# A change to a kernel

A Trainium2 kernel in raw Bass. Each change is traced through the code before it is run; then its result is given, and at the end why.

## The inputs

From the reference program:

~~~python
D_MODEL = 1024
BATCH = 1
SEQ = 256
DEPTH = 2
HEAD_DIM = 64
N_Q_HEADS = 8
N_KV_HEADS = 2
GQA_GROUP = N_Q_HEADS // N_KV_HEADS
ATTN_WIDTH = N_Q_HEADS * HEAD_DIM
KV_WIDTH = N_KV_HEADS * HEAD_DIM
QKV_COLS = ATTN_WIDTH + 2 * KV_WIDTH
CONV_WIDTH = D_MODEL - ATTN_WIDTH
IN_COLS = QKV_COLS + 3 * CONV_WIDTH
D_FF = 2752
BLOCK = 128
WINDOW = 128
N_BUCKETS = 32
MAX_DISTANCE = 128
GRID_W = 64
ROPE_THETA = 10000.0
SHORT_K = 3
HYENA_EMB = 33
HYENA_FILTER_WIDTH = 64
HYENA_MIN_DECAY = math.log(1e-2) / 0.3
HYENA_MAX_DECAY = math.log(1e-2) / 1.5
EPS = 1e-6
NEG_INF = -1e30
N_EVEN = (DEPTH + 1) // 2
N_ODD = DEPTH // 2
DEPTH_2 = 1
MEM_LEN = 256
LRU_WIDTH = 512
LRU_BLOCKS = 8
LRU_BLOCK = LRU_WIDTH // LRU_BLOCKS
CONV_WIDTH_2 = 4
LRU_C = 8.0
MLA_HEADS = 8
QK_NOPE = 64
QK_ROPE = 32
QK_HEAD = QK_NOPE + QK_ROPE
V_DIM = 64
Q_LORA = 256
KV_LORA = 128
MLA_WIDTH = MLA_HEADS * V_DIM
Q_BLOCK = 128
MIX_WIDTH = LRU_WIDTH + MLA_WIDTH
OFF_Y = LRU_WIDTH
MEM_HEADS = 4
def setup_inputs(seed=0):
    out = dict(first_inputs(seed))
    for name, value in second_inputs(seed + 1).items():
        if name != "x":
            out[name + "_2"] = value
    return out
def setup_inputs(seed=0):
    import zlib
    import numpy as np
    out = dict(_drawn_inputs(seed))
    spreads = {}
    factors = {'rel_table': 3.23,
     'norm_g': 3.282,
     'a_qk_g': 8.0,
     'a_sink': 8.0,
     'b_conv_b': 7.248,
     'c_qk_g': 8.0,
     'd_conv_b': 4.168,
     'd_f_b1': 4.389,
     'd_f_b2': 4.673,
     'd_f_b3': 3.906,
     'd_f_freq': 7.364,
     'lru_b_a_2': 64.0,
     'lru_b_i_2': 64.0,
     'q_a_norm_2': 2.679,
     'mla_q_norm_2': 3.827,
     'mla_k_norm_2': 2.885,
     'mem_attn_norm_2': 8.0,
     'mem_norm_2': 8.0,
     'mem_q_norm_2': 8.0,
     'mem_k_norm_2': 8.0,
     'ffn_conv_b_2': 64.0,
     'lru_conv_b_2': 3.65,
     'lru_out_norm_2': 4.334,
     'mla_out_norm_2': 4.944,
     'ffn_norm_2': 8.0}
    for name, (base, spread) in spreads.items():
        noise = np.random.default_rng([zlib.crc32(name.encode()), seed]).standard_normal(out[name].shape)
        drawn = base * np.exp(spread * noise) if base else spread * noise
        out[name] = __import__('jax').numpy.asarray(drawn.astype(out[name].dtype))
    for name, factor in factors.items():
        out[name] = (out[name] * factor).astype(out[name].dtype)
    return out
~~~

## The kernel

This version passes the check below. Parts that the changes do not touch are left out, as marked.

~~~python
import math
import numpy as np
import concourse.bass as bass
from concourse import mybir
ACT = mybir.ActivationFunctionType
ALU = mybir.AluOpType
AXX = mybir.AxisListType.X
F32 = mybir.dt.float32
F32R = mybir.dt.float32r
I32 = mybir.dt.int32
P = 128
S = 256
D = 1024
KD = D // P
HD = 64
NFF = 22
UNIT = 8 * P
# ... lines 18 to 21 left out
PARTS = 4
HEAD_MODS = 6
PADL, PADR = 3, 3
PW = S + PADL + PADR
NPROJ = 19
# ... lines 27 to 33 left out
    at, out = 0, {}
# ... lines 35 to 38 left out
PARAM, N_PARAM = columns([
# ... lines 40 to 46 left out
CONST, N_CONST = columns([
    ("ones", P), ("ident", P), ("ind2", 8 * 16), ("ind1", 8 * 16), ("indt", 8 * P), ("swap", P), ("swap96", P), ("krsel", P),
    ("cf", 2 * S), ("sf", 2 * S), ("ci", 2 * S), ("si", 2 * S), ("cos", S), ("sin", S)])
BIAS, N_BIAS = columns([("rel_table", 8), ("onehot", 512), ("mask", 512)])
FILTER, N_FILTER = columns([("z", S), ("w1", 64), ("w2", 64), ("w3", 64), ("w4", 1024), ("decay", 2 * 512)])
# ... lines 52 to 58 stand in the diff
    for f, (a, b, late) in enumerate([(HEAD_MODS, 20, 1), (22, 34, 1), (34, 46, 0), (46, 48, 2)]):
        n = b - a
        ffns[f] = {(k * (NFF - 1)) // n: a + k for k in range(n)}
        for c, i in ffns[f].items():
            for r in range(MOD_ROWS):
                h = 2 * c + late + r
                rows.setdefault((f, h // 2, h % 2), []).append((i, r))
# ... lines 66 to 72 stand in the diff
    items = [(("mod", i), ITEM) for i in range(HEAD_MODS)]
    units = []
# ... lines 75 to 82 left out
    def proj(name, n):
        for k in range(0, n, 3):
            items.append(((name, k // 3), min(3, n - k) * UNIT))
            if name == "win0" and k + 3 in WIN_MODS:
                items.append((("mod", WIN_MODS[k + 3]), ITEM))
        units.extend(((name, j), (name, j // 3), UNIT * (j % 3)) for j in range(n))
# ... lines 89 to 101 left out
WEIGHTS = [name for name, _ in ITEMS if name[0] != "mod"]
PLACE = {name: i for i, name in enumerate(WEIGHTS)}
# ... lines 104 to 111 stand in the diff
        return "pool"
    if name[0] in ("wout0", "wout1") and name[1] < 3:
# ... lines 114 to 122 left out
    def mark(self, family, *key, n=1):
        self.now[family] = self.now.get(family, 0) + n
        assert (family, key) not in self.found, (family, key)
        self.found[family, key] = self.now[family]
        return self.sem(family), n
    def at(self, family, *key):
        if self.known is not None:
            return self.sem(family), self.known[family, key]
        return self.sem(family), 1
def build(nc, stream, param_d, const_d, bias_d, filter_d, x_d, mem_d, pos_d, c_d, out_d, known):
    sig = Signals(nc, known)
    mark, at = sig.mark, sig.at
    def sb(name, cols, dt=F32):
        return nc.alloc_sbuf_tensor(name, [P, cols], dt)
    ring = sb("ring", RING * ITEM)
    WH = sb("WH", PARTS * UNIT, F32R)
    WL = sb("WL", PARTS * UNIT, F32R)
    par, con = sb("par", N_PARAM), sb("con", N_CONST)
    def chunks(name, n, dt=F32):
# ... lines 142 to 147 stand in the diff
    KF = kf_flat.rearrange("p (a f c) -> p a f c", a=2, f=2)
    MIX = mix_flat.rearrange("p (c t) -> p c t", t=S)
    PR = sb("PR", NPROJ * PW)[:, :].rearrange("p (c t) -> p c t", t=PW)
    pr_flat = PR.rearrange("p c t -> p (c t)")
    scr = sb("scr", 2 * ITEM)
    knorm, cond = sb("knorm", 8), sb("cond", D)
# ... lines 154 to 160 stand in the diff
    V = att[:, 2048:3072].rearrange("p (t n) -> p t n", t=2)
    small = sb("small", 25)
    rates = sb("rates", 48)
    tmp = chunks("tmp", 2)
    G32 = tmp[:, 1, :]
# ... lines 166 to 171 stand in the diff
    sc = scr[:, 0:1024].rearrange("p (a q k) -> p a q k", a=2, q=2)
# ... lines 173 to 176 left out
    def prm(name, i=0, n=1, rows=P):
        a = PARAM[name][0] + i
        return par[0:rows, a:a + n]
# ... lines 180 to 182 left out
    def bst(name, rows=P):
# ... lines 184 to 190 left out
    def slot(name):
# ... lines 192 to 202 left out
        last = {}
# ... lines 204 to 221 left out
    def part(which, u, k, m=P):
        return which[:, (u % PARTS) * UNIT + k * m:(u % PARTS) * UNIT + (k + 1) * m]
# ... lines 224 to 233 left out
    body = slice(PADL, PADL + S)
# ... lines 235 to 262 left out
    HEADS = {
# ... lines 264 to 278 left out
    def gqa_head(h):
        lo = HD * (h % 2)
        return dict(q=PR[lo:lo + HD, h // 2, body], k=PR[lo:lo + HD, 4 + h // 4, body],
                    v=[V[:, t, HD * (h // 4):HD * (h // 4) + HD] for t in range(2)])
    def mla_head(h):
        return dict(q=q96[h], k=k96[h], v=[V[:, t, 64 * h:64 * h + 64] for t in range(2)])
# ... lines 285 to 309 stand in the diff
    X1 = scr4(0)
# ... lines 311 to 324 left out
    def first_unit(name):
        return UNIT_AT[name, 0]
# ... lines 327 to 330 left out
    def norm_parts(key):
        return lambda k: ("norm_high", key, k), lambda k: ("norm_low", key, k)
    def att_read(a, c):
        return ("mixed" if a == "m" else "low_att"), a, c
    ROPE_ORDER = {"c": (4, 0, 5, 1, 2, 3), "mq": range(8), "mk": range(8)}
    CONV_BANK = (3, 2, 0, 3)
    with nc.Block() as block:
        @block.sync
        def _(sp):
            sp.dma_start(par[:, :], param_d).then_inc(*mark("par_in", n=16))
            sp.dma_start(cond[:, :], c_d.partition_broadcast(P)).then_inc(*mark("c_in", n=16))
            sp.dma_start(con[:, 0:2 * P], const_d[:, 0:2 * P]).then_inc(*mark("ones_in", n=16))
            for name, n in ITEMS:
                if name[0] == "mod":
                    i = name[1]
# ... lines 346 to 351 stand in the diff
                            sp.wait_ge(*at("low_conv", l, 3))
                    sp.dma_start(mod_slots[k], stream[ITEM_AT[name], :, 0:n]).then_inc(sig.sem(f"mod_landed{k}"), 16)
                else:
                    i = PLACE[name]
                    if i == RING - 1:
                        sp.wait_ge(*at("mod_read", HEAD_MODS - 1))
                    if i >= RING:
                        for w in item_read(WEIGHTS[i - RING]):
                            sp.wait_ge(*at(*w))
                    sp.dma_start(slot(name), stream[ITEM_AT[name], :, 0:n])\
                        .then_inc(sig.sem(f"slot_landed{i % RING}"), 16)
                if name == ("ffn", 0, 3):
                    sp.dma_start(con[:, 2 * P:N_CONST], const_d[:, 2 * P:N_CONST]).then_inc(*mark("con_in", n=16))
                if name == ("mod", 1):
                    sp.dma_start(X, x_d).then_inc(*mark("x_in", n=16))
                if name == ("ffn", 0, 2):
                    sp.wait_ge(*at("mod_read", 4))
                    sp.dma_start(kf_flat[0:32, 0:N_BIAS], bias_d).then_inc(*mark("bias_in", n=16))
                    sp.dma_start(posi, pos_d.partition_broadcast(P)).then_inc(*mark("pos_in", n=16))
# ... lines 371 to 378 stand in the diff
                if name == ("ffn", 2, 1):
                    sp.wait_ge(*at("mod_read", MODS_OF[2][0] - 1))
                    sp.dma_start(scr[:, 0:N_FILTER], filter_d).then_inc(*mark("filter_in", n=16))
                if name == ("wout2", 2):
                    sp.wait_ge(*at("lru_out", 3))
                    sp.dma_start(memt, mem_d).then_inc(*mark("mem_in", n=16))
            for m in range(KD):
                sp.wait_ge(*at("x_added", "ffn4", m))
                sp.dma_start(out_d[:, m, :], X[:, m, :]).then_inc(*mark("out_stored", m, n=16))
            sp.wait_ge(*at("out_stored", KD - 1))
        @block.tensor
        def _(pe):
            reader = {}
            def take(b, *who):
                if b in reader:
                    pe.wait_ge(*at(*reader[b]))
                reader[b] = who
# ... lines 396 to 411 left out
            def norm_follows(k):
                def between(j):
                    if j == 2:
                        take(6, "stat_root", k)
                    norm_sum_chunk(k, j - 2)
                return between
# ... lines 418 to 499 left out
            def filter_step(c):
# ... lines 501 to 520 left out
                if 16 <= c < 20:
                    a, f = (c - 16) // 2, c % 2
                    take(6 + f, "spectrum", a, f)
                    pe.wait_ge(*at("even_odd"))
                    for t in range(2):
# ... lines 526 to 561 stand in the diff
                r, n, o = N["rows"], len(N["src"]), N["base"]
                take(6, "head_root", k)
                pe.wait_ge(*at("head_squared", k))
                for j in range(n):
                    last = pe.matmul(bank[6][o:o + 16, 0:S], cst(N["ind"], 16 * j, 16, r), head_sq(k, j),
                                     start=(j == 0), stop=(j == n - 1))
                last.then_inc(*mark("head_sum", k))
            def head_spread(k):
                N = HEADS[k]
                r, o = N["rows"], N["base"]
                pe.wait_ge(*at("head_rstd", k))
                for j in range(len(N["src"])):
                    b = head_bank(k, j)
# ... lines 575 to 581 stand in the diff
                for i, j in enumerate(ROPE_ORDER[k]):
                    take(i % 4, "turned_sin", k, j)
# ... lines 584 to 590 stand in the diff
                    hd = A["heads"][h]
                    take(4 + h % 2, *(("scored", a, h) if A["sink"] else ("exped", a, h)))
                    for w in waits(h):
# ... lines 594 to 596 left out
                                         hd["k"], start=True, stop=True)
# ... lines 598 to 609 stand in the diff
                scores(1)
                for h in range(n):
# ... lines 612 to 614 left out
                    for t in range(2):
                        for u in range(2):
# ... lines 617 to 643 stand in the diff
                            pe.wait_ge(*at("z_ready"))
# ... lines 645 to 657 left out
                    def convolve(h):
                        if h == 0:
                            spectrum(1)
                        if 3 <= h < 7:
# ... lines 662 to 667 left out
                                                 cst("ci" if a2 == 0 else "si", f * S, S), start=(i == 0), stop=(i == 3))
# ... lines 669 to 675 stand in the diff
            w = slot(("lru", 0)).rearrange("p (d g c m) -> p d g c m", d=2, g=2, c=4)
            m = slot(("mla", 0))
# ... lines 678 to 747 left out
        def _(act):
            rstd_read, hstd_read = [], []
            sq_read, cursor = [], [0, 0]
            def split_to(last):
                while cursor[0] <= min(last, len(UNITS) - 1):
                    u = cursor[0]
                    act.wait_ge(*landed(UNITS[u][1]))
                    if u >= PARTS:
                        act.wait_ge(*at(*unit_used(u - PARTS)))
                    act.activation(part_all(WH, u), raw(u), ACT.Copy).then_inc(*mark("high", u))
                    cursor[0] += 1
            def load_table(func):
                act.activation(small[:, 24:25], prm("eps"), func).then_inc(*mark("table", cursor[1]))
                act.wait_ge(*at("table", cursor[1]))
                cursor[1] += 1
# ... lines 763 to 844 left out
            def filter_step(c):
# ... lines 846 to 861 left out
                if 17 <= c < 21:
                    a, f = (c - 17) // 2, (c - 17) % 2
                    act.wait_ge(*at("spectrum_sum", a, f))
                    act.activation(KF[:, a, f, :], bank[6 + f], ACT.Copy).then_inc(*mark("spectrum", a, f))
            def copies(name, dst, ahead=PARTS - 1, between=lambda j: None):
                n = PROJ[name]["n"]
                u0 = first_unit(name)
                split_to(u0)
                for j in range(n):
                    if j % 2 == 0:
                        act.wait_ge(*at("product", name, j))
# ... lines 873 to 878 stand in the diff
                for j in range(n - 1):
                    split_to(u0 + j + PARTS)
                    between(j)
            def splits_and_norm(name, n, k):
                load_table(ACT.Sqrt)
                begin_squares(k)
                per = KD // n
                waits = added(name)
                def between(j):
                    for c in range(per * (j - 1), per * j):
                        if c >= 0:
                            square(k, c, waits)
# ... lines 891 to 895 left out
            def head_squares(k, waits):
# ... lines 897 to 906 left out
            def head_root(k):
                o = HEADS[k]["base"]
# ... lines 909 to 915 stand in the diff
            def attention(a, between=lambda h: None):
                A = ATT[a]
                n = len(A["heads"])
                def exps(h):
# ... lines 920 to 925 left out
                    for t in range(2):
                        src = sc[:, h % 2, t, :] if A["sink"] else bank[4 + h % 2][:, t * S:(t + 1) * S]
                        last = act.activation(pr[:, h % 2, t, :], src, ACT.Exp, bias=small[:, 2 * (h % 2) + t:2 * (h % 2) + t + 1],
                                              scale=1.0 if A["sink"] else A["scale"],
                                              accum_out=small[:, 4 + 2 * (h % 2) + t:5 + 2 * (h % 2) + t])
                    last.then_inc(*mark("exped", a, h))
                def leave(h):
                    per = P // A["dv"]
# ... lines 934 to 941 stand in the diff
                        exps(h + 1)
# ... lines 943 to 954 left out
            for l in range(2):
# ... lines 956 to 958 left out
                name, a = f"win{l}", "ac"[l]
                def between(j):
                    if j == 6:
# ... lines 962 to 974 stand in the diff
            def between(j):
                if j == 3:
                    squares_pair("cq", lambda c: [("dve_copied", "win2", 1), ("act_copied", "win2", 0)],
                                 "ckv", lambda c: [("act_copied", "win2", 2)])
                if j == 5:
                    roots("cq", "ckv")
# ... lines 981 to 1034 left out
            def between(j):
                if j == 1:
                    squares("mem", lambda c: [("mem_in",)])
                if j == 4:
                    root("mem")
# ... lines 1040 to 1042 left out
            def between(j):
                if j == 0:
                    squares("memx", added("wout2"))
                if j == 3:
                    head_squares("memk", [("dve_copied", "wmk", 3), ("act_copied", "wmk", 2)])
# ... lines 1048 to 1065 left out
        def _(pool):
# ... lines 1067 to 1071 left out
            def pool_conv(o, t, src, first, taps, w, b, done):
                tap = lambda k: src[:, first + k:first + k + S]
                ins = pool.tensor_scalar(o, tap(0), w(0), b, ALU.mult, ALU.add)
                for k in range(1, taps):
                    step(ins)
                    step(pool.tensor_scalar(t, tap(k), w(k), None, ALU.mult))
                    ins = pool.tensor_tensor(o, o, t, ALU.add)
# ... lines 1079 to 1111 left out
                        step(pool.tensor_tensor(h, h, LRU[1]["I"][:, c, :], ALU.add))
# ... lines 1113 to 1119 left out
        def _(dve):
            steps, cursor = [0], [0]
            def link(ins):
                steps[0] += 1
                ins.then_inc(*mark("dve_step", steps[0]))
                dve.wait_ge(*at("dve_step", steps[0]))
            def split_to(last):
                while cursor[0] <= min(last, len(UNITS) - 1):
                    u = cursor[0]
                    if low_engine(u) == "dve":
                        dve.wait_ge(*at("high", u))
                        dve.tensor_tensor(part_all(WL, u), raw(u), part_all(WH, u).bitcast(F32), ALU.subtract)\
                            .then_inc(*mark("low_dve", u))
                    cursor[0] += 1
# ... lines 1134 to 1159 left out
                    dve.scalar_tensor_tensor(o, N["src"][:, c, :], N["gain"][:, c:c + 1], norm_rstd(k),
                                             ALU.mult, ALU.mult).then_inc(*mark(*scaled(k, c)))
# ... lines 1162 to 1196 left out
            def add_x(stage, m, src, gate):
                if gate is None:
                    ins = dve.tensor_tensor(X[:, m, :], src, X[:, m, :], ALU.add)
                else:
                    ins = dve.scalar_tensor_tensor(X[:, m, :], src, gate[:, m:m + 1], X[:, m, :], ALU.mult, ALU.add)
                ins.then_inc(*mark("x_added", stage, m))
            def conv(o, src, first, taps, w, b, last=None):
                tap = lambda k: src[:, first + k:first + k + S]
                link(dve.tensor_scalar(o, tap(0), w(0), b, ALU.mult, ALU.add))
                for k in range(1, taps):
                    ins = dve.scalar_tensor_tensor(o, tap(k), w(k), o, ALU.mult, ALU.add)
                    if k < taps - 1 or last is None:
                        link(ins)
                    else:
                        ins.then_inc(*mark(*last))
            def ffn(f):
# ... lines 1213 to 1252 left out
                gate = None
                if f < 4:
                    dve.wait_ge(*at("ada_gate", f // 2, 2 * (f % 2)))
                    gate = adav[:, 3 * (f // 2) + 2 * (f % 2), 1, :]
# ... lines 1257 to 1290 left out
            def filter_step(c):
# ... lines 1292 to 1299 left out
                if 8 <= c < 12:
                    a, t = (c - 8) // 2, c % 2
                    dve.wait_ge(*at("filter", a, t))
                    ins = dve.tensor_tensor(h_dec[:, a, t, :], bank[6 + t], fst("decay", 512 * t, 512), ALU.mult)
# ... lines 1304 to 1315 left out
            def copies(name, dst, ahead=PARTS - 1, between=lambda j: None):
                n = PROJ[name]["n"]
                u0 = first_unit(name)
                split_to(u0)
                for j in range(n):
                    if j % 2 == 1:
                        dve.wait_ge(*at("product", name, j))
                        dve.tensor_copy(dst(j), src_of(name, j)).then_inc(*mark("dve_copied", name, j))
                    split_to(min(u0 + j + PARTS, u0 + n - 1 + ahead))
                    between(j)
            def resid(name, gate, between=lambda m: None):
                u0, per = first_unit(name), PROJ[name]["per"]
                split_to(u0 + PARTS - 1)
                for m in range(KD):
                    dve.wait_ge(*at("product", name, m))
                    add_x(name, m, bank[m % 4][:, 0:S], gate)
                    if m < KD - 1 and m % per == per - 1:
# ... lines 1333 to 1346 stand in the diff
                    dve.wait_ge(*at("head_spread", k, j | 1))
                    dve.scalar_tensor_tensor(s, s, N["gain"][j], head_bank(k, j)[0:N["rows"], (j % 2) * S:(j % 2 + 1) * S],
                                             ALU.mult, ALU.mult).then_inc(*mark("head_normed", k, j))
            def rope(k):
                cos, sin, _, r = ROPES[k]
                order = ROPE_ORDER[k]
# ... lines 1353 to 1365 left out
            def attention(a, between=lambda h: None):
                A = ATT[a]
                n = len(A["heads"])
                per = P // A["dv"]
                def neg(h):
                    return small[:, 2 * (h % 2):2 * (h % 2) + 2]
                def maxima(h):
# ... lines 1373 to 1376 left out
                    if A["sink"]:
                        for t in range(2):
                            ins = dve.scalar_tensor_tensor(sc[:, h % 2, t, :], bank[4 + h % 2][:, t * S:(t + 1) * S], A["scale"],
# ... lines 1380 to 1383 left out
                        ins = dve.tensor_scalar(neg(h), mx, prm("sink", h), -1.0, ALU.max, ALU.mult)
                    else:
                        link(dve.tensor_reduce(mx, bank[4 + h % 2].rearrange("p (q k) -> p q k", q=2), AXX, ALU.max))
                        ins = dve.tensor_scalar(neg(h), mx, -A["scale"], None, ALU.mult)
                    ins.then_inc(*mark("negmax", a, h))
                def low(c):
# ... lines 1390 to 1396 stand in the diff
                    if h + 1 < n:
# ... lines 1398 to 1420 left out
            for l in range(2):
                if l == 0:
                    norm_parts_of(("sub", 0, 0))
                else:
                    norm(("sub", 1, 0))
                ffn(2 * l)
# ... lines 1427 to 1458 stand in the diff
                        c = (j - 7) % 4
                        o = (MIX[:, 4 + c, :], X1[:, c, :], VH[:, c, :])[(j - 7) // 4]
                        conv(o, PR[:, j, :], PADL - 1, 3, lambda k: prm("dconv_w", 12 * k + j - 7), prm("dconv_b", j - 7))
                    def between(j):
                        if j == 10:
                            head_inverse("c")
                        if j == 12:
                            head_scale("c")
                        if j >= 12:
                            short_conv(j - 1)
                        if j >= 16:
                            z_mul(j - 16)
# ... lines 1471 to 1476 left out
                    def convolved(h):
                        if h < 2:
                            dve.wait_ge(*at("z_spectrum", h))
                            zc, zs = bank[2 * h], bank[2 * h + 1]
                            kc, ks = KF[:, 0, h, :], KF[:, 1, h, :]
# ... lines 1482 to 1505 left out
            def between(j):
                if j == 7:
                    for k in ("cq", "ckv"):
                        norm(k)
                if 5 <= j < 9:
                    c = j - 5
                    dve.wait_ge(*at(*copied("win2", 4 + c)))
                    conv(LRU[0]["X"][:, c, :], PR[:, c, :], 0, 4, lambda k: prm("lconv_w", 4 * k + c),
                         prm("lconv_b", c), last=("lru_in", c))
# ... lines 1515 to 1521 left out
                link(dve.tensor_tensor(L["I"], L["I"], L["X"], ALU.mult))
# ... lines 1523 to 1589 left out
def constants():
    con = np.zeros((P, N_CONST), np.float32)
# ... lines 1592 to 1621 left out
    rows = (np.arange(P) % 64) // 2
# ... lines 1623 to 1645 left out
def lay_out(i):
# ... lines 1647 to 1651 left out
    for n, src in (("a", "a_qk_g"), ("c", "c_qk_g")):
        for k, what in enumerate(("qg", "kg")):
            put_p(f"{n}_{what}", np.tile(f[src][0, k], 2)[:, None])
    put_p("sink", np.tile(f["a_sink"][0], (P, 1)))
    for name, src in (("bconv_w", "b_conv_w"), ("bconv_b", "b_conv_b"), ("dconv_w", "d_conv_w"), ("dconv_b", "d_conv_b"),
                      ("skip", "d_skip"), ("attn_norm", "attn_norm_2"), ("lconv_w", "lru_conv_w_2"),
                      ("lconv_b", "lru_conv_b_2"), ("l_ba", "lru_b_a_2"), ("l_bi", "lru_b_i_2"), ("l_lam", "lru_lambda_2"),
                      ("qa_norm", "q_a_norm_2"), ("kva_norm", "kv_a_norm_2"), ("lru_norm", "lru_out_norm_2"),
                      ("mla_norm", "mla_out_norm_2"), ("mem_attn_norm", "mem_attn_norm_2"), ("mem_norm", "mem_norm_2"),
                      ("memq_norm", "mem_q_norm_2"), ("memk_norm", "mem_k_norm_2"), ("ffn_norm", "ffn_norm_2"),
# ... lines 1662 to 1672 left out
    con, bi, fi = constants()
# ... lines 1674 to 1681 left out
    def ffn(n, w1, w3, w2):
# ... lines 1683 to 1685 left out
        for j in range(NFF + 1):
            rows = [a[:, j].reshape(P, -1), b[:, j].reshape(P, -1)] if j < NFF else []
            blocks["ffn", n, j] = np.concatenate(rows + ([c[j - 1]] if j else []), 1)
    def proj(name, w, per=3):
        a = chunked(w)
        for k in range(0, a.shape[1], per):
            blocks[name, k // per] = a[:, k:k + per]
    for l in range(2):
        for k in range(2):
# ... lines 1695 to 1701 stand in the diff
    gates = np.zeros((P, 2, 2, 4, P), np.float32)
    for d in range(2):
        for g, src in enumerate(("lru_w_a_2", "lru_w_i_2")):
# ... lines 1705 to 1722 left out
    turned = lambda a: np.ascontiguousarray(a[0].T.reshape(KD, P, S).transpose(1, 0, 2))
    return {"stream": stream, "params": par, "consts": con, "bias": bi, "filter": fi, "x": turned(f["x"]),
            "mem": turned(f["mem_2"]), "positions": f["positions_2"], "c": f["c"]}
def kernel(**inputs):
    import concourse.bacc as bacc
    from concourse.bass_utils import run_bass_kernel_spmd
# ... lines 1729 to 1735 stand in the diff
        known = build(nc, *args, out, known)
# ... lines 1737 to 1739 left out
~~~

## The check

Each version is built for the chip and then run in the instruction-level simulator with its race detector on. The run must end, and the outputs must be finite and agree with the reference within bounds. A version can fail by a data race, a semaphore race, a deadlock, NaN or inf, wrong values, a read of memory that it has not written, or a refusal by the build. The simulator fills memory that was never written with NaN and refuses most reads of bytes that still belong to an earlier tile.

## Change 1, to the kernel above

~~~diff
--- before.py
+++ after.py
@@ -52,7 +52,7 @@
 def mod_plan():
     slot = {i: i for i in range(HEAD_MODS)}
     slot.update({i: i % 4 for i in range(HEAD_MODS, 20)})
-    slot.update({20: 0, 21: 1})
+    slot.update({20: 0, 21: 4})
     slot.update({i: i % 4 for i in range(22, 34)})
     slot.update({i: 2 + i % 2 for i in range(34, 48)})
     ffns, rows = {}, {}
@@ -66,7 +66,7 @@
     win = {3: 20, 6: 21}
     for j, i in win.items():
         for r in range(MOD_ROWS):
-            rows.setdefault(("win0", j + r), []).append((i, r))
+            rows.setdefault(("win0", j - 2 + r), []).append((i, r))
     return slot, ffns, rows, win
 MOD_SLOT, MODS_OF, MOD_ROW_AT, WIN_MODS = mod_plan()
 def stream_plan():
@@ -104,8 +104,13 @@
 COLS = dict(ITEMS)
 ITEM_AT = {name: i for i, (name, _) in enumerate(ITEMS)}
 UNIT_AT = {name: i for i, (name, _, _) in enumerate(UNITS)}
+WIN0_ORDER = list(range(7)) + [k + c for c in range(4) for k in (11, 15, 7)]
+def conv_role(j):
+    return (j - 7) // 3, ("input", "factor", "gate")[(j - 7) % 3]
 def low_engine(u):
     name = UNITS[u][0]
+    if name[0] == "win0" and name[1] >= 7:
+        return "pool"
     if name[0] in ("w1", "w3", "w2"):
         return "pool" if name[0] == "w2" else "dve"
     if name[0] in ("win0", "win1") and name[1] >= 12:
@@ -142,6 +147,7 @@
         return sb(name, n * S, dt)[:, :].rearrange("p (c t) -> p c t", t=S)
     X = chunks("X", KD)
     XH, XL = chunks("XH", KD, F32R), chunks("XL", KD, F32R)
+    MH, ML = chunks("MH", KD, F32R), chunks("ML", KD, F32R)
     SQ = chunks("SQ", KD)
     kf_mix = sb("kf_mix", 2 * 2 * 512 + KD * S)[:, :]
     kf_flat, mix_flat = kf_mix[:, 0:2048], kf_mix[:, 2048:4096]
@@ -154,7 +160,7 @@
     modv = sb("modv", 144)
     adav = sb("adav", 2 * 3 * 16)[:, :].rearrange("p (i k c) -> p i k c", k=2, c=8)
     SG, GH, GL = chunks("SG", 2), chunks("GH", 2, F32R), chunks("GL", 2, F32R)
-    hstd, hrstd = sb("hstd", S), sb("hrstd", S)
+    hstd = sb("hstd", S)
     att = sb("att", ITEM)
     pr = att[:, 0:1024].rearrange("p (a q k) -> p a q k", a=2, q=2)
     pt = att[:, 1024:2048].rearrange("p (a k q) -> p a k q", a=2, k=2)
@@ -166,6 +172,8 @@
     mrope = chunks("mrope", 2)
     rel_line_d = nc.dram_tensor("rel_line", [8, 512], F32)
     bank = [nc.alloc_psum_tensor(f"bank{b}", [P, 512], F32)[:, :] for b in range(8)]
+    def halves(name):
+        return (MH, ML) if name in ("a", "wout0") else (XH, XL)
     mod_slots = [scr[:, 0:ITEM], scr[:, ITEM:2 * ITEM], pr_flat[:, 0:ITEM], att[:, :], kf_mix[:, 0:ITEM],
                  ring[:, (RING - 1) * ITEM:RING * ITEM]]
     rel = scr[:, ITEM:2 * ITEM].rearrange("p (h m) -> p h m", m=384)
@@ -285,25 +293,37 @@
     def mem_head(h):
         return dict(q=PR[:, h, body], k=MK[:, h, :], v=[V[:, t, P * h:P * h + P] for t in range(2)])
     ATT = {
-        "a": dict(heads=[gqa_head(h) for h in range(8)], dv=64, scale=HD ** -0.5, sink=True),
+        "a": dict(heads=[gqa_head(h) for h in range(8)], dv=64, scale=HD ** -0.5, sink=True, bank=3),
         "c": dict(heads=[gqa_head(h) for h in range(8)], dv=64, scale=HD ** -0.5, sink=False),
         "m": dict(heads=[mla_head(h) for h in range(8)], dv=64, scale=96 ** -0.5, sink=False),
         "e": dict(heads=[mem_head(h) for h in range(4)], dv=P, scale=P ** -0.5, sink=False),
     }
+    def att_out(a, c):
+        if "bank" in ATT[a]:
+            return bank[ATT[a]["bank"]][:, (c % 2) * S:(c % 2 + 1) * S]
+        return bank[c % 4][:, 0:S]
     PROJ = {name: dict(n=n, kc=KD, per=1) for name, n in
             (("win0", 19), ("win1", 19), ("win2", 12), ("wout0", 8), ("wout1", 8), ("wout2", 8), ("wmk", 4), ("wmq", 4))}
     PROJ["wmo"] = dict(n=8, kc=4, per=2)
+    PROJ["win0"]["banks"] = 3
+    def proj_bank(name, j):
+        return j % PROJ[name].get("banks", 4)
     RESID = ("wout0", "wout1", "wout2", "wmo")
     def copied(name, j):
         if name in RESID:
             return "x_added", name, j
+        if name == "win0" and j >= 7:
+            c, role = conv_role(j)
+            return ("act_copied", name, j) if role == "input" else (f"conv_{role}", c)
         return ("act_copied" if j % 2 == 0 else "dve_copied"), name, j
     def src_of(name, j):
-        s = bank[j % 4][:, 0:S]
+        s = bank[proj_bank(name, j)][:, 0:S]
         return s.rearrange("p (t n) -> p t n", t=2) if name in ("win0", "win1") and j == 6 else s
     def proj_dst(name, j):
         if name == "win2":
             return PR[:, (j + 8) % 12, body]
+        if name == "win0" and j >= 7:
+            return PR[:, WIN0_ORDER[j], body]
         return V[:, :, 0:P] if name in ("win0", "win1") and j == 6 else PR[:, j, body]
     def scr4(i, n=4):
         return scr[:, i * S:(i + n) * S].rearrange("p (c t) -> p c t", t=S)
@@ -346,6 +366,9 @@
                     k = MOD_SLOT[i]
                     for p in [p for p in range(i) if MOD_SLOT[p] == k][-1:]:
                         sp.wait_ge(*at("mod_read", p))
+                    if i == WIN_MODS[6]:
+                        sp.wait_ge(*at("line_out"))
+                        sp.wait_ge(*at("pos_angle"))
                     for l in range(2):
                         if i == MODS_OF[2 * l + 1][0]:
                             sp.wait_ge(*at("low_att", "ac"[l], 3))
@@ -371,8 +394,8 @@
                 if name == ("ffn", 0, 14):
                     sp.wait_ge(*at("line_ready"))
                     sp.dma_start(rel_line_d.ap(), line).then_inc(*mark("line_out", n=16))
-                if name == ("win0", 6):
-                    sp.wait_ge(*at("mod_read", WIN_MODS[6]))
+                if name == ("win0", 2):
+                    sp.wait_ge(*at("mod_read", 17))
                     sp.wait_ge(*at("line_out"))
                     skew = bass.AP(rel_line_d, 1, [[1, P], [512, 8], [1, 384]])
                     sp.dma_start(rel, skew).then_inc(*mark("rel_in", n=16))
@@ -526,36 +549,47 @@
                         last = pe.matmul(bank[6 + f], cst("cf" if a == 0 else "sf", t * S + f * P, P),
                                          eo[:, a, t, :], start=(t == 0), stop=(t == 1))
                     last.then_inc(*mark("spectrum_sum", a, f))
-            def proj(name, high, low, between=lambda j: None):
+            def projection(name, high, low, order=None):
                 q = PROJ[name]
                 kc, per = q["kc"], q["per"]
-                def passes(j, parts):
+                high_x, low_x = halves(name)
+                def passes(j, parts, ks=None, last_ks=True):
                     u = UNIT_AT[name, j // per]
-                    blk, b = (j % per) * kc, j % 4
+                    blk, b = (j % per) * kc, proj_bank(name, j)
                     tokens = name in ("win0", "win1") and j == 6
                     for p in parts:
-                        w, x = {"hh": (WH, XH), "hl": (WH, XL), "lh": (WL, XH)}[p]
-                        if p == "hh":
+                        w, x = {"hh": (WH, high_x), "hl": (WH, low_x), "lh": (WL, high_x)}[p]
+                        opens = p == "hh" and (ks is None or ks[0] == order[0])
+                        if opens:
                             take(b, *copied(name, j))
                             pe.wait_ge(*at("high", u))
                         if p == "lh":
                             pe.wait_ge(*at(*low_of(u)))
                         for t in (range(2) if tokens else (0,)):
-                            for k in range(kc):
+                            for k in (ks or range(kc)):
                                 if j == 0 and p != "lh":
                                     pe.wait_ge(*at(*(high(k) if p == "hh" else low(k))))
-                                first, wk = p == "hh" and k == 0 and t == 0, part(w, u, blk + k)
+                                first, wk = opens and k == (ks or [0])[0] and t == 0, part(w, u, blk + k)
                                 lhs, rhs, o = (x[:, k, t * P:(t + 1) * P], wk, bank[b][:, t * P:(t + 1) * P]) if tokens \
                                     else (wk, x[:, k, :], bank[b][:, 0:S])
                                 last = pe.matmul(o, lhs, rhs, start=first, stop=(p == parts[-1] and k == kc - 1),
                                                  skip_group_check=True)
                     return last
-                for j in range(2):
-                    passes(j, ["hh", "lh"])
+                order = order or list(range(kc))
+                return passes
+            def proj_first(name, passes, groups=(None,)):
+                for ks in groups:
+                    for j in range(2):
+                        passes(j, ["hh", "lh"], ks)
                 for j in range(2):
                     passes(j, ["hl"]).then_inc(*mark("product", name, j))
-                for j in range(2, q["n"]):
-                    passes(j, ["hh", "hl", "lh"]).then_inc(*mark("product", name, j))
+            def unit(name, passes, j):
+                passes(j, ["hh", "hl", "lh"]).then_inc(*mark("product", name, j))
+            def proj(name, high, low, between=lambda j: None, groups=(None,)):
+                passes = projection(name, high, low, [k for g in groups for k in g or ()])
+                proj_first(name, passes, groups)
+                for j in range(2, PROJ[name]["n"]):
+                    unit(name, passes, j)
                     between(j)
             def head_sum(k):
                 N = HEADS[k]
@@ -575,7 +609,7 @@
                     if j % 2 == 0:
                         take(N.get("bank", 4) + j // 2, "head_normed", k, j + 1)
                     a = CONST["indt"][0] + P * j
-                    pe.matmul(b[0:r, (j % 2) * S:(j % 2 + 1) * S], con[o:o + 16, a:a + r], hrstd[o:o + 16, :],
+                    pe.matmul(b[0:r, (j % 2) * S:(j % 2 + 1) * S], con[o:o + 16, a:a + r], hstd[o:o + 16, :],
                               start=True, stop=True).then_inc(*mark("head_spread", k, j))
             def rope(k):
                 cos, sin, swap, r = ROPES[k]
@@ -584,7 +618,7 @@
                     pe.wait_ge(*at("head_normed", k, j))
                     pe.matmul(bank[i % 4][0:r, 0:S], swap, HEADS[k]["src"][j], start=True, stop=True)\
                         .then_inc(*mark("swapped", k, j))
-            def attention(a, waits, between=lambda h: None):
+            def attention(a, waits, between=lambda h: None, fill=lambda h, k: None):
                 A = ATT[a]
                 n = len(A["heads"])
                 def scores(h):
@@ -598,12 +632,17 @@
                     last.then_inc(*mark("scores", a, h))
                 def attend(h):
                     per = P // A["dv"]
-                    b, lo = (h // per) % 4, A["dv"] * (h % per)
-                    if h % per == 0:
-                        take(b, *att_read(a, h // per))
+                    c, lo = h // per, A["dv"] * (h % per)
+                    if h % per == 0 and "bank" in A:
+                        if c == 0:
+                            take(A["bank"], *att_read(a, n // per - 1))
+                        if c >= 2:
+                            pe.wait_ge(*at(*att_read(a, c - 2)))
+                    elif h % per == 0:
+                        take(c % 4, *att_read(a, c))
                     pe.wait_ge(*at("turned", a, h))
                     for u in range(2):
-                        last = pe.matmul(bank[b][lo:lo + A["dv"], 0:S], A["heads"][h]["v"][u], pt[:, h % 2, u, :],
+                        last = pe.matmul(att_out(a, c)[lo:lo + A["dv"], :], A["heads"][h]["v"][u], pt[:, h % 2, u, :],
                                          start=(u == 0), stop=(u == 1))
                     last.then_inc(*mark("attended", a, h))
                 scores(0)
@@ -617,27 +656,44 @@
                             last = pe.transpose(bank[6 + h % 2][:, u * S + t * P:u * S + (t + 1) * P],
                                                 pr[:, h % 2, t, u * P:(u + 1) * P], ident)
                     last.then_inc(*mark("probs_turned", a, h))
+                    fill(h, 0)
                     if h + 2 < n:
                         scores(h + 2)
+                    fill(h, 1)
                     if h > 0:
                         attend(h - 1)
+                    fill(h, 2)
                 attend(n - 1)
+            def win0_and_attention():
+                passes = projection("win0", *norm_parts(("sub", 0, 1)))
+                proj_first("win0", passes)
+                for j in range(2, 8):
+                    unit("win0", passes, j)
+                pe.wait_ge(*at("con_in"))
+                head_sum("a")
+                unit("win0", passes, 8)
+                head_spread("a")
+                unit("win0", passes, 9)
+                def fill(h, k):
+                    last = passes(10 + h, [("hh", "hl", "lh")[k]])
+                    if k == 2:
+                        last.then_inc(*mark("product", "win0", 10 + h))
+                attention("a", lambda h: [("head_normed", "a", 5)], fill=fill)
+                unit("win0", passes, 18)
             pe.wait_ge(*at("ones_in"))
             norm(("sub", 0, 0))
             for l in range(2):
                 ffn(2 * l)
                 a = "ac"[l]
                 def between(j):
-                    if l == 0 and j == 8:
-                        pe.wait_ge(*at("con_in"))
                     if j == 8:
                         head_sum(a)
                     if j == 11:
                         head_spread(a)
-                proj(f"win{l}", *norm_parts(("sub", l, 1)), between=between)
                 if l == 0:
-                    attention("a", lambda h: [("head_normed", "a", 5)])
+                    win0_and_attention()
                 else:
+                    proj(f"win{l}", *norm_parts(("sub", l, 1)), between=between)
                     for t in range(2):
                         take(4 + t, "z_copied", t)
                         if t == 0:
@@ -669,7 +725,8 @@
                             last.then_inc(*mark("conv_sum", c))
                     attention("c", lambda h: [("rotated", "c", h // 2), ("rotated", "c", 4 + h // 4)], convolve)
                 proj(f"wout{l}", lambda k: ("mixed", a, k) if k < 4 else ("high_conv", l, k - 4),
-                     lambda k: ("low_att", a, k) if k < 4 else ("low_conv", l, k - 4), between=norm_follows(("sub", l, 2)))
+                     lambda k: ("low_att", a, k) if k < 4 else ("low_conv", l, k - 4), between=norm_follows(("sub", l, 2)),
+                     groups=((4, 5, 6, 0, 1, 2), (7, 3)))
                 norm_end(("sub", l, 2), 6)
                 ffn(2 * l + 1)
             proj("win2", *norm_parts("attn2"), between=lambda j: norm_pair("cq", "ckv") if j == 4 else None)
@@ -873,6 +930,28 @@
                         act.activation(dst(j), src_of(name, j), ACT.Copy).then_inc(*mark("act_copied", name, j))
                     split_to(min(u0 + j + PARTS, u0 + n - 1 + ahead))
                     between(j)
+            def win0_copies():
+                u0 = first_unit("win0")
+                split_to(u0)
+                for j in range(7):
+                    if j % 2 == 0:
+                        win0_copy(j)
+                    split_to(u0 + j + PARTS)
+                    if j == 5:
+                        head_squares("a", [("dve_copied", "win0", 5), ("act_copied", "win0", 4)])
+                win0_copy(7)
+                split_to(u0 + 7 + PARTS)
+                head_root("a")
+                load_table(ACT.Exp)
+                split_to(u0 + 8 + PARTS)
+            def win0_copy(j):
+                act.wait_ge(*at("product", "win0", j))
+                act.activation(proj_dst("win0", j), src_of("win0", j), ACT.Copy).then_inc(*mark("act_copied", "win0", j))
+            def win0_with_head(h):
+                j = 9 + h
+                if conv_role(j)[1] == "input":
+                    win0_copy(j)
+                split_to(first_unit("win0") + j + PARTS)
             def splits(name, n, between):
                 u0 = first_unit(name)
                 split_to(u0 + PARTS - 1)
@@ -909,7 +988,7 @@
                 act.wait_ge(*at("head_sum", k))
                 for w in hstd_read[-1:]:
                     act.wait_ge(*at(*w))
-                hstd_read.append(("head_rstd", k))
+                hstd_read.append(("head_spread", k, len(HEADS[k]["src"]) - 1))
                 a = PARAM["eps"][0]
                 act.activation(hstd[o:o + 16, :], bank[6][o:o + 16, 0:S], ACT.Sqrt, bias=par[o:o + 16, a:a + 1],
                                scale=1.0 / HEADS[k]["width"]).then_inc(*mark("head_root", k))
@@ -934,8 +1013,8 @@
                     if h % per == per - 1:
                         c = h // per
                         act.wait_ge(*at("attended", a, h))
-                        o = PR[:, c, body] if a == "m" else XH[:, c, :]
-                        act.activation(o, bank[c % 4][:, 0:S], ACT.Copy).then_inc(*mark("mixed", a, c))
+                        o = PR[:, c, body] if a == "m" else halves(a)[0][:, c, :]
+                        act.activation(o, att_out(a, c), ACT.Copy).then_inc(*mark("mixed", a, c))
                 exps(0)
                 for h in range(n):
                     if h + 1 < n:
@@ -962,13 +1041,16 @@
                         head_squares(a, [("dve_copied", name, 5), ("act_copied", name, 4)])
                     if j == 9:
                         head_root(a)
-                copies(name, lambda j: proj_dst(name, j), between=between)
-                load_table(ACT.Exp)
-                if l == 1:
+                if l == 0:
+                    win0_copies()
+                    attention("a", win0_with_head)
+                else:
+                    copies(name, lambda j: proj_dst(name, j), between=between)
+                    load_table(ACT.Exp)
                     for t in range(2):
                         act.wait_ge(*at("z_turned", t))
                         act.activation(ZT[:, t, :], bank[4 + t], ACT.Copy).then_inc(*mark("z_copied", t))
-                attention(a)
+                    attention("c")
                 splits_and_norm(f"wout{l}", 8, ("sub", l, 2))
                 ffn(2 * l + 1)
             norm("attn2", added("ffn3"))
@@ -1333,14 +1415,15 @@
                         split_to(u0 + m // per + PARTS)
                     between(m)
             def split_conv(l, c):
-                dve.tensor_copy(XH[:, 4 + c, :], MIX[:, 4 + c, :]).then_inc(*mark("high_conv", l, c))
+                mh, ml = halves(f"wout{l}")
+                dve.tensor_copy(mh[:, 4 + c, :], MIX[:, 4 + c, :]).then_inc(*mark("high_conv", l, c))
                 dve.wait_ge(*at("high_conv", l, c))
-                dve.tensor_tensor(XL[:, 4 + c, :], MIX[:, 4 + c, :], XH[:, 4 + c, :].bitcast(F32), ALU.subtract)\
+                dve.tensor_tensor(ml[:, 4 + c, :], MIX[:, 4 + c, :], mh[:, 4 + c, :].bitcast(F32), ALU.subtract)\
                     .then_inc(*mark("low_conv", l, c))
             def head_inverse(k):
                 o = HEADS[k]["base"]
                 dve.wait_ge(*at("head_root", k))
-                dve.reciprocal(hrstd[o:o + 16, :], hstd[o:o + 16, :]).then_inc(*mark("head_rstd", k))
+                dve.reciprocal(hstd[o:o + 16, :], hstd[o:o + 16, :]).then_inc(*mark("head_rstd", k))
             def head_scale(k):
                 N = HEADS[k]
                 for j, s in enumerate(N["src"]):
@@ -1390,7 +1473,8 @@
                     if a == "m":
                         return
                     dve.wait_ge(*at("mixed", a, c))
-                    dve.tensor_tensor(XL[:, c, :], bank[c % 4][:, 0:S], XH[:, c, :].bitcast(F32), ALU.subtract)\
+                    mh, ml = halves(a)
+                    dve.tensor_tensor(ml[:, c, :], att_out(a, c), mh[:, c, :].bitcast(F32), ALU.subtract)\
                         .then_inc(*mark("low_att", a, c))
                 maxima(0)
                 for h in range(n):
@@ -1427,32 +1511,35 @@
                 norm(("sub", l, 1))
                 name = f"win{l}"
                 if l == 0:
-                    dve.wait_ge(*at("line_out"))
-                    def gated_conv(j):
-                        c = j - 15
-                        dve.wait_ge(*at("act_copied", name, j - j % 2))
-                        dve.wait_ge(*at("dve_copied", name, j - 1 + j % 2))
-                        link(dve.tensor_tensor(PR[:, 11 + c, body], PR[:, 11 + c, body], PR[:, j, body], ALU.mult))
-                        o = MIX[:, 4 + c, :]
-                        conv(o, PR[:, 11 + c, :], PADL - 1, 3, lambda k: prm("bconv_w", 4 * k + c), prm("bconv_b", c))
-                        link(dve.tensor_tensor(o, o, PR[:, 7 + c, body], ALU.mult))
-                    def between(j):
+                    u0 = first_unit(name)
+                    split_to(u0)
+                    for j in range(7):
+                        if j % 2 == 1:
+                            dve.wait_ge(*at("product", name, j))
+                            dve.tensor_copy(proj_dst(name, j), src_of(name, j)).then_inc(*mark("dve_copied", name, j))
+                        split_to(u0 + j + PARTS)
                         mod_rows("win0", j)
-                        if j == 10:
-                            head_inverse("a")
-                        if j == 12:
-                            head_scale("a")
-                        if j >= 17:
-                            gated_conv(j - 2)
-                    copies(name, lambda j: proj_dst(name, j), between=between)
-                    dve.wait_ge(*at("product", name, 18))
+                    head_inverse("a")
+                    head_scale("a")
+                    def conv_unit(j):
+                        c, role = conv_role(j)
+                        src, g, o = src_of(name, j), PR[:, 11 + c, :], MIX[:, 4 + c, :]
+                        if role == "factor":
+                            dve.wait_ge(*at("act_copied", name, j - 1))
+                            dve.wait_ge(*at("product", name, j))
+                            dve.tensor_tensor(g[:, body], g[:, body], src, ALU.mult).then_inc(*mark("conv_factor", c))
+                            dve.wait_ge(*at("conv_factor", c))
+                            conv(o, g, PADL - 1, 3, lambda k: prm("bconv_w", 4 * k + c), prm("bconv_b", c))
+                        if role == "gate":
+                            dve.wait_ge(*at("product", name, j))
+                            dve.tensor_tensor(o, o, src, ALU.mult).then_inc(*mark("conv_gate", c))
+                            dve.wait_ge(*at("conv_gate", c))
+                            split_conv(0, c)
+                    conv_unit(8)
                     dve.wait_ge(*at("rel_in"))
-                    def rest(h):
-                        if h < 2:
-                            gated_conv(17 + h)
-                        elif h < 6:
-                            split_conv(0, h - 2)
-                    attention("a", rest)
+                    attention("a", lambda h: conv_unit(9 + h))
+                    conv_unit(17)
+                    conv_unit(18)
                 else:
                     def short_conv(j):
                         dve.wait_ge(*at(*copied(name, j)))
@@ -1695,7 +1782,10 @@
             ffn(2 * l + k, f["ffn_w1"][l, k], f["ffn_w3"][l, k], f["ffn_w2"][l, k])
         w = f["w_in"][l]
         k0, k1 = w[:, 512:576], w[:, 576:640]
-        proj(f"win{l}", np.concatenate([w[:, :512], k0, k0, k1, k1, w[:, 640:]], 1))
+        w = np.concatenate([w[:, :512], k0, k0, k1, k1, w[:, 640:]], 1)
+        if l == 0:
+            w = w.reshape(D, 19, P)[:, WIN0_ORDER].reshape(D, 19 * P)
+        proj(f"win{l}", w)
         proj(f"wout{l}", f["w_out"][l])
     w = padded(f["w_in_2"][0], D, 12 * P)
     proj("win2", np.concatenate([w[:, 8 * P:], w[:, :8 * P]], 1))
@@ -1729,7 +1819,7 @@
     arrays = lay_out(inputs)
     known = None
     for _ in range(2):
-        nc = bacc.Bacc("TRN2", target_bir_lowering=False, num_devices=1, dynamic_dma_scratch_size=4096)
+        nc = bacc.Bacc("TRN2", target_bir_lowering=False, num_devices=1, dynamic_dma_scratch_size=256)
         args = [nc.dram_tensor(f"in_{n}", a.shape, mybir.dt.from_np(a.dtype), kind="ExternalInput").ap()
                 for n, a in arrays.items()]
         out = nc.dram_tensor("out", (P, KD, S), F32, kind="ExternalOutput").ap()
~~~

### Trace

1. Hunks in order.
- `mod_plan`: mod 21 moves from slot 1 to slot 4 (`kf_mix[:, 0:ITEM]`), and the rows of mods 20 and 21 come two units earlier.
- `WIN0_ORDER`, `conv_role`, `low_engine`: the conv units of win0 are reordered, with their low halves on Pool.
- `MH`, `ML` are added and `hrstd` goes.
- `halves`, `att_out` (bank 3 in two column halves for "a"), `proj_bank` (win0 on banks 0 to 2), `copied`, `proj_dst`.
- sp: waits `line_out` and `pos_angle` for mod 21; `rel` loads at `("win0", 2)`.
- PE: `projection`, grouped k order for wout, `win0_and_attention` with `fill`, new `attend` waits.
- ACT: `win0_copies`, `win0_with_head`; `hstd_read` now names `head_spread`.
- DVE: `conv_unit`, in-place reciprocal.
- Host: permuted weights. DMA scratch goes from 4096 to 256.

2. Does mod 21 hit live bytes in slot 4? With `ITEM` three units it is 3072 columns: `kf_flat` (2048) and MIX chunks 0 to 3. The conv outputs `MIX[:, 4 + c, :]` start at 2048 + 4·256 = 3072, just outside. The earlier tenant is mod 4, covered by the `mod_read` loop. `line` and `posi` are guarded by `line_out` and `pos_angle`; their view lines and the marker of `pos_angle` are left out.

3. The row times: `modv` has 144 columns for 48 mods, so three rows each. Mod 20 falls on j = 1, 2, 3 and mod 21 on 4, 5, 6, all inside `for j in range(7)`. DVE lost its own `line_out` wait, but it must see mod 21 land, and sp issues that load after `line_out`. The order survives transitively.

4. `rel` occupies scr's second half, slot 1. Its last mod is now 17 (17 % 4 = 1), and `sp.wait_ge(*at("mod_read", 17))` covers it. DVE still waits for `rel_in` before `attention`.

5. Is the conv mapping right? Units 7, 8, 9 hold chunks 11, 15, 7; units 16, 17, 18 hold 14, 18, 10. `conv_role(16)` is (3, "input") and `proj_dst` writes PR 14. The factor multiplies PR[11 + c] by the PSUM product, the taps follow, and the gate multiplies by the PSUM product of chunk 7 + c. Each instruction has one PSUM tensor input, which is legal. The formula equals the removed `gated_conv`. Host width: 512 + 256 + 1664 = 2432 = 19·128, so the reshape holds.

6. Bank rotation of win0: unit 10 takes bank 1, whose reader is `act_copied` 7; unit 12 takes bank 0, whose reader is `conv_gate` 0, done by DVE in its `conv_unit(9)` at h = 0; unit 18 takes bank 0 after `conv_gate` 2. ACT raises high u0+12 in `win0_copies` and u0+13 at h = 0; `fill(3, 0)` needs u0+13. The chain does not close on itself. `head_sum("a")` comes before unit 8, while ACT waits for product 7 and then `head_sum`; this also progresses.

7. `fill` splits one accumulation into three calls. Only "hh" has `opens`, so only its k = 0 starts the bank. Scores (banks 4, 5) and attend (bank 3) go elsewhere in between. The sum is kept.

8. Grouped wout: order is [4, 5, 6, 0, 1, 2, 7, 3]. `opens` is true for the group starting at 4 and false for (7, 3), so nothing is cleared twice. j = 0 waits for `high(k)` on each k, and "hl" later waits for every low. `MH`/`ML` have their writers under `halves("a")` and `halves("wout0")`. XH is free for win0's running passes.

9. `hstd` in place: input and output are identical ranges, and `head_spread` waits for `head_rstd`. The next `head_root` waits for the last spread of the previous kind. For "a" then "c" the spread of "a" is long past. The calls for mq, mk and memk on PE are left out, so a cycle there cannot be excluded from the print.

10. Space: MH and ML add 16384 bytes, `hrstd` returns 1024 and the scratch 3840, so 11520 more are needed. `RING` and `N_PARAM` are left out, so no total can be formed. The printed DMAs are all issued from sp; the smaller scratch touches none of them.

11. Now bank 3. `att_out("a", c)` is `bank[3][:, (c % 2) * S:(c % 2 + 1) * S]`. `attend` does `take` at c = 0 only, and for c >= 2 waits for `att_read(a, c - 2)`, that is `low_att`. Run it:
- h = 0, 1 write columns 0 to 255, partitions 0 to 63 and 64 to 127; `attended` a, 1 is raised in PE iteration 2.
- ACT then reads columns 0 to 255 (`mixed` a, 0), and DVE reads them again after `mixed` (`low_att` a, 0).
- h = 2 (c = 1): no bank wait at all, only `turned` a, 2. It writes partitions 0 to 63, columns 256 to 511, of the same bank.
- h = 4 (c = 2): waits for `low_att` 0, not for `low_att` 1, whose readers use the other half.

Are the halves enough? The Trainium skill's PSUM page says no: engines must be kept apart by bank and 32-partition quadrant, and disjoint columns of one bank still collide, a TensorE write against an ACT or DVE read included. Quadrants 0 and 1 are shared here.

12. Does another edge order it? Before attend(2) PE waits for `exped` 3 (through the transposes of h = 3), `turned` 2, the bank 5 reader `scored` 3, and `act_copied` 10 for unit 13. ACT's loop begins each trip with `exps(h + 1)`, so `exped` 3 comes at the head of trip 2. `leave(1)` cannot finish before `attended` 1 from PE iteration 2. If `leave` follows PE's one-head delay, it comes after `exped` 3. DVE's `low(0)` is later still, behind `mixed` 0. The exact places of `leave` and `low` in the loops are left out; an earlier place of `leave` (trip 1) would order ACT's read through `exped` 3.

13. The intent tells which is likelier: a wait on c - 2 with two halves is needed only if c - 1 is still being read while c is written. The removed code gave each c its own bank, `b = (h // per) % 4`, so that overlap was harmless there. Elsewhere the passing code keeps a bank exclusive: `head_scale` waits for `("head_spread", k, j | 1)`, both halves, before reading either. The accumulation itself is safe, since each u pair runs uninterrupted; the start clears bits and not data.

14. Weighing: the data flow, the mods and the weight order hold. The worst place is bank 3, with PE writing one half while ACT or DVE reads the other, and no printed wait between c - 1 and c. Lesser risks are space and the unseen `head_spread` order for mq and mk. The forecast is a PSUM bank conflict in attention "a", reported as a race.

Verdict before the run: it fails with a data race (chance of passing: 40 in 100).

### Result

The version failed with a data race.

~~~text
PsumBankConflict: PSUM bank conflict (core 0): PE WRITE(bank3) and the earlier DVE READ(bank3) both use PSUM bank 3, partitions 0-31, and nothing orders them: the earlier instruction is DVE instruction #389 and engine PE is only synchronized with DVE instructions through #388.
Prior Instruction I-16750 : DVE TensorTensor wait:S[mixed]>=1 out=[dt.float32r@ML_set:[[2048, 128], [1, 256]]] in=[dt.float32@bank3_set:[[512, 128], [1, 256]], dt.float32@MH_set:[[2048, 128], [1, 256]]] op=AluOpType.subtract  update:S[low_att]++1
Current Instruction I-2905 :  PE Matmult wait:S[turned]>=3 out=[dt.float32@bank3_set+256:[[512, 64], [1, 256]]] in=[dt.float32@att_set+1024:[[3072, 128], [1, 256]], dt.float32@att_set+2048:[[3072, 128], [1, 64]]] start_tensor_calc=True stop_tensor_calc=False tile_size=(128, 64) tile_position=(0, 0) 
~~~

## Trying a fix

Step 11 found this fault. DVE #389 is `low_att` for c = 0 on bank 3; the matmul at `bank3_set+256` waiting for `turned` >= 3 is `attend(2)`, c = 1, and PE knows DVE only through #388. It needs `att_read(a, c - 1)`, from c = 1.

~~~diff
--- before.py
+++ after.py
@@ -637,6 +637,6 @@
                         if c == 0:
                             take(A["bank"], *att_read(a, n // per - 1))
-                        if c >= 2:
-                            pe.wait_ge(*at(*att_read(a, c - 2)))
+                        if c >= 1:
+                            pe.wait_ge(*at(*att_read(a, c - 1)))
                     elif h % per == 0:
                         take(c % 4, *att_read(a, c))
~~~

`low_att` c - 1 follows `mixed` c - 1, so one wait orders both readers before the next chunk's write; the wait for c - 2 is implied. `attended` 1 is raised one PE iteration before `attend(2)`, and DVE's `conv_unit(9 + h)` needs only products of iteration h - 1, so a cycle is unlikely. No space or semaphore is added. The remaining risk is a hidden later fault, such as the in-place `hstd` order for mq and mk. Chance of passing: 80 in 100.

The patched version passed the check.

The patched version passed, so in the simulator one wait for c - 1 orders the bank and closes no cycle; it was not run on a chip. It cures the fault and keeps bank 3, giving up the overlap of writing chunk c while chunk c - 1 is read. "needs only products" is too narrow: factor units also wait for `act_copied`, j - 1. The places of `leave` and `low` are left out of the print, so the forecast that no cycle closes was a guess; the pass shows that none does, but not where the two stand.

## Why change 1 failed

The deciding rule is in the PSUM page of the Trainium skill: two engines that access one bank and 32-partition quadrant at the same time collide, whatever the address. Before the change each chunk of attention "a" had its own bank, `b = (h // per) % 4`, with a `take(b, *att_read(a, h // per))`. The change put all four chunks in bank 3 and let the write of c = 1 start without a wait for DVE's read of c = 0.

By the same page, an overlap on trn2 raises `PSUM_COLLISION` and the reader mostly gets wrong data, so on a chip the failing version ends in an error, probably with wrong values, whenever the two meet (not run).

The trace in hindsight. The forecast before the run was right. Step 11 decided it: c = 1 has "no bank wait at all". Steps 12 and 13 rested on left-out places of `leave` and `low` and on a guess at intent; the message settles that DVE's read falls one instruction beyond what PE is synchronized with. Whether ACT's read was also unordered is not shown. The doubts on space (step 10) and on mq and mk (step 9) were not named faults; the patched version keeps those lines and passes.

To carry over. When a change packs successive results into column halves of one PSUM bank, check that each new write is ordered, by its own wait or by another edge, after the readers of the other half too wherever the two share a quadrant, because the conflict is by bank and quadrant and not by column.
